# A change to a kernel

A Trainium2 kernel in Tile. Each change is traced through the code before it is run; then its result is given, and at the end why.

## The inputs

From the reference program:

~~~python
D_MODEL = 2048
BATCH = 1
SEQ = 256
DEPTH = 1
N_BRANCH = 4
BR_WIDTH = 512
LRU_BLOCKS = 8
LRU_BLOCK = BR_WIDTH // LRU_BLOCKS
LRU_CONV = 4
LRU_C = 8.0
ATT_GROUPS = ((128, 1), (512, 4), (2048, 16))
ATT_HEADS_PER_GROUP = 4
ATT_HEAD_DIM = BR_WIDTH // ATT_HEADS_PER_GROUP
ATT_HEADS = len(ATT_GROUPS) * ATT_HEADS_PER_GROUP
ATT_QKV = ATT_HEADS * ATT_HEAD_DIM
ATT_SPAN = 128
N_BUCKETS = 32
MAX_DISTANCE = 2048
NEG_INF = -1e30
RWKV_HEAD = 64
RWKV_HEADS = BR_WIDTH // RWKV_HEAD
DECAY_RANK = 64
ICLR_RANK = 64
RWKV_GN_EPS = 64e-5
RWKV_SHIFT_W = 3 * BR_WIDTH + DECAY_RANK + ICLR_RANK
CONF_KERNEL = 31
LN_EPS = 1e-5
ALPHA = (2.0 * DEPTH) ** 0.25
BETA = (8.0 * DEPTH) ** -0.25
IN_SPLITS = (
    BR_WIDTH, BR_WIDTH,
    ATT_QKV, ATT_QKV, ATT_QKV, BR_WIDTH,
    BR_WIDTH, BR_WIDTH, BR_WIDTH, DECAY_RANK, ICLR_RANK, BR_WIDTH,
    BR_WIDTH, BR_WIDTH, BR_WIDTH,
    N_BRANCH * D_MODEL,
)
D_IN = sum(IN_SPLITS)
_first_inputs = setup_inputs
~~~

The reference program's inputs, by name, type and shape:

~~~text
x: float32 [1, 256, 2048]
att_rel_bias: float32 [32, 12]
w_in: float32 [1, 2048, 18048]
b_in: float32 [1, 18048]
lru_conv_w: float32 [1, 4, 512]
lru_conv_b: float32 [1, 512]
lru_gate_a_w: float32 [1, 8, 64, 64]
lru_gate_a_b: float32 [1, 512]
lru_gate_x_w: float32 [1, 8, 64, 64]
lru_gate_x_b: float32 [1, 512]
lru_lambda: float32 [1, 512]
rwkv_mu: float32 [1, 1664]
rwkv_w0: float32 [1, 512]
rwkv_w_up: float32 [1, 64, 512]
rwkv_a0: float32 [1, 512]
rwkv_a_up: float32 [1, 64, 512]
rwkv_k_k: float32 [1, 512]
rwkv_k_a: float32 [1, 512]
rwkv_r_k: float32 [1, 8, 64]
rwkv_gn_g: float32 [1, 512]
rwkv_gn_b: float32 [1, 512]
conf_dw_w: float32 [1, 31, 512]
conf_dw_b: float32 [1, 512]
conf_ln_g: float32 [1, 512]
conf_ln_b: float32 [1, 512]
w_br: float32 [1, 4, 512, 2048]
w_out: float32 [1, 2048, 2048]
ln_g: float32 [1, 2048]
ln_b: float32 [1, 2048]
~~~

## The kernel

This version passes the check below.

~~~python
import math
from collections import deque
from contextlib import ExitStack
import numpy as np
import concourse.bass as bass
import concourse.tile as tile
from concourse import mybir
from concourse._compat import with_exitstack
F32 = mybir.dt.float32
F32R = mybir.dt.float32r
AF = mybir.ActivationFunctionType
ALU = mybir.AluOpType
AX = mybir.AxisListType
PSUM = bass.MemoryType.PSUM
DRAM = bass.MemoryType.DRAM
P = 128
T = 256
DM = 2048
KT = DM // P
KP = 2
BW = 512
NJ = BW // P
CH = 64
NCH = T // CH
ALPHA = 2.0 ** 0.25
DECAY = math.exp(-0.5)
NEG = -1e30
LRU_C = 8.0
AHEAD = 400
C_AX, C_AG, C_Q, C_K, C_V, C_BG = 0, 512, 1024, 2560, 4096, 5632
C_R, C_CK, C_CV, C_WA, C_CG = 6144, 6656, 7168, 7680, 7808
C_DV, C_DL, C_DG, C_M = 8320, 8832, 9344, 9856
PK_CONV, PK_CONVB, PK_GAB, PK_GXB, PK_LAM, PK_W0, PK_A0, PK_KK, PK_KA, PK_RK = 0, 4, 5, 6, 7, 8, 9, 10, 11, 12
PK_GNG, PK_GNB, PK_DWB, PK_CG, PK_CB, PK_DW = 13, 14, 15, 16, 17, 18
N_PK = 49
CS_ID, CS_MASK, CS_SCAN, CS_HS, CS_BLK, CS_ONE, CS_X0 = 0, 128, 256, 512, 544, 672, 800
N_CS = 1312
DISTANCES = ((127, 1, 129), (3, 4, 64), (15, 16, 16))
N_HOT = 209
ONE_PASS = ((0, 512),), ((0, 512), (512, 256), (768, 256))
TWO_PASS = ((1536, 512), (1024, 512), (512, 512)), ((1536, 512), (1024, 512))
class Paced:
    def __init__(self, tc, engine):
        self.tc, self.engine, self.side = tc, engine, False
    def __getattr__(self, name):
        f = getattr(self.engine, name)
        def call(*a, **k):
            ins = f(*a, **k)
            if self.side:
                self.tc.keep_in_program_order(ins)
            return ins
        return call
@with_exitstack
def tile_hybrid(
    ctx, tc, x, x_t, w_in, b_col, b_row, pk, mu, gate_a, gate_x, w_up, rel, w_br, w_out, ln_g, ln_b,
    cst, bsel, hot, out,
):
    nc = tc.nc
    S, G, PE = nc.scalar, nc.gpsimd, nc.tensor
    V = Paced(tc, nc.vector)
    cp = ctx.enter_context(tc.tile_pool(name="cp", bufs=1))
    ap = ctx.enter_context(tc.tile_pool(name="ap", bufs=1))
    rp = ctx.enter_context(tc.tile_pool(name="rp", bufs=1))
    wp = ctx.enter_context(tc.tile_pool(name="wp", bufs=1))
    xp = ctx.enter_context(tc.tile_pool(name="xp", bufs=1))
    bp = ctx.enter_context(tc.tile_pool(name="bp", bufs=1))
    pss = ctx.enter_context(tc.tile_pool(name="pss", bufs=4, space=PSUM))
    psb = ctx.enter_context(tc.tile_pool(name="psb", bufs=4, space=PSUM))
    dp = ctx.enter_context(tc.tile_pool(name="dp", bufs=1, space=DRAM))
    def big(tag, bufs, name, dt=F32):
        pool = ap if tag in ("mx4", "tt") else xp if tag in ("yh", "yl") else bp
        return pool.tile([P, NJ, T], dt, tag=tag, name=name, bufs=bufs)
    def tt(name, dt=F32):
        return big("tt", 5, name, dt)
    def rk(name, dt=F32):
        return big("rk", 12, name, dt)
    def ra(name, shape, dt=F32):
        return bp.tile(shape, dt, tag="ra", name=name, bufs=6)
    def bank(name):
        return psb.tile([P, 512], F32, tag="pb", name=name)
    zero = ra("zero", [P, 512], mybir.dt.bfloat16)
    V.memset(zero, 0.0)
    idle = psb.tile([P, 512], F32, tag="pb", name="idle")
    for _ in range(9):
        PE.matmul(idle, zero[:, 0:P], zero, start=True, stop=True)
    x2 = xp.tile([P, KT, 2, T], F32R, tag="x2", name="x2")
    xh, xl = x2[:, :, 0, :], x2[:, :, 1, :]
    xr = x_t.rearrange("(k p) t -> p k t", p=P)
    def load(t, src):
        tc.keep_in_program_order(nc.sync.dma_start(t, src))
    def load_x(k, n):
        xs = rk("xs")[:, 0:n, :]
        load(xs, xr[:, k : k + n, :])
        return xs
    def split_x(xs, k, n):
        V.tensor_copy(xh[:, k : k + n, :], xs)
        V.tensor_tensor(xl[:, k : k + n, :], xs, xh[:, k : k + n, :].bitcast(F32), op=ALU.subtract)
    bc = cp.tile([P, 141], F32, name="bc")
    cs = cp.tile([P, CS_BLK], F32, name="cs")
    sums = cp.tile([P, CS_X0 - CS_BLK], F32R, name="sums")
    pkt = cp.tile([P, NJ, N_PK], F32, name="pkt")
    mut = cp.tile([P, 13], F32, name="mut")
    upt = cp.tile([P, BW], F32, name="upt")
    bd = []
    def load_parameters():
        for _ in range(4):
            yield pause()
        load(bc, b_col)
        load(mut, mu)
        yield pause()
        load(pkt, pk)
        yield pause()
        load(upt, w_up)
        yield pause()
        load(cs, cst[:, 0:CS_BLK])
        t = rk("sums_f").rearrange("p a b -> p (a b)")[:, 0 : CS_X0 - CS_BLK]
        load(t, cst[:, CS_BLK:CS_X0])
        V.tensor_copy(sums, t)
        yield pause()
        blocks = rk("blocks")
        V.memset(blocks, 0.0)
        bd.extend((blocks[:, :, 0:P], blocks[:, :, P:T]))
        for t, src in zip(bd, (gate_a, gate_x)):
            s4 = src.rearrange("(j e) i o -> i j e o", e=2)
            load(t[0:64, :, 0:64], s4[:, :, 0, :])
            load(t[64:128, :, 64:128], s4[:, :, 1, :])
            yield pause()
    ident = cs[:, CS_ID : CS_ID + P]
    mask = cs[:, CS_MASK : CS_MASK + P]
    blk = sums[:, 0:P]
    ones = sums[:, P : 2 * P]
    scanm = cs[:, CS_SCAN : CS_SCAN + T]
    hsel = cs[:, CS_HS : CS_HS + 32]
    eps_ln = cp.tile([P, 1], F32, name="eps_ln")
    V.memset(eps_ln, 1e-5)
    eps_gn = cp.tile([P, 1], F32, name="eps_gn")
    V.memset(eps_gn, 64e-5)
    def col(i, j):
        return pkt[:, j, i : i + 1]
    def bcol(c):
        return bc[:, c // P : c // P + 1]
    side = deque()
    credit = [0.0]
    def pump(budget):
        V.side = True
        credit[0] = min(credit[0], 0.0) + budget
        while side and credit[0] > 0:
            try:
                cost = next(side[0])
                credit[0] -= cost
            except StopIteration:
                side.popleft()
        V.side = False
    def pause():
        credit[0] = 0.0
        return 1.0
    def drain():
        pump(1e12)
    def fetch(src, c0, n, k, nk, queue=None):
        if nk == 1:
            raw = rk("raw1").rearrange("p a b -> p (a b)")[:, 0:n].rearrange("p (k n) -> p k n", k=1)
        else:
            raw = rp.tile([P, nk, n], F32, tag="raw", name="raw", bufs=4)
        ins = (queue or nc.sync).dma_start(raw, src[:, k : k + nk, c0 : c0 + n])
        if queue:
            tc.keep_in_program_order(ins)
        return raw
    def split(src, c0, n, k, nk, raw=None):
        raw = raw or fetch(src, c0, n, k, nk)
        h = wp.tile([P, nk, n], F32R, tag="wh", name="wh", bufs=3)
        l = wp.tile([P, nk, n], F32R, tag="wl", name="wl", bufs=3)
        with tc.high_priority(offset=AHEAD):
            S.copy(h, raw)
            V.tensor_tensor(l, raw, h.bitcast(F32), op=ALU.subtract)
        return h, l
    def pieces(nk, n):
        kn = KP * 512 // n
        return [(k, kn) for k in range(0, nk, kn)]
    w_in_r = w_in.rearrange("(k p) c -> p k c", p=P)
    w_br_r = w_br.rearrange("(k p) c -> p k c", p=P)
    w_out_r = w_out.rearrange("(k p) c -> p k c", p=P)
    def columns(n):
        ps = [pss.tile([P, 2, T], F32, tag="ps", name="ps") for _ in range((n // P + 1) // 2)]
        return [ps[j // 2][:, j % 2, :] for j in range(n // P)]
    def multiply(ps, h, l, k0, kn, nk, rh, rl, j0=0):
        for j in range(j0, len(ps)):
            for k in range(kn):
                kk = k0 + k
                for i, (w, r) in enumerate(((h, rh), (h, rl), (l, rh))):
                    PE.matmul(
                        ps[j],
                        w[:, k, (j - j0) * P : (j - j0 + 1) * P],
                        r[:, kk, :],
                        start=(kk == 0 and i == 0 and j % 2 == 0),
                        stop=(kk == nk - 1 and i == 2),
                        skip_group_check=True,
                    )
    def channel_major(src, nk, c0, n, rh, rl, budget):
        ps = columns(n)
        for k0, kn in pieces(nk, n):
            multiply(ps, *split(src, c0, n, k0, kn), k0, kn, nk, rh, rl)
            pump(budget * n * kn / (512 * KP))
        return ps
    def wide(c0, stream):
        ps = [pss.tile([P, 512], F32, tag="ps", name="ps") if stream else bank("psq") for _ in range(NJ)]
        for k0, kn in pieces(KT, 512):
            raw = fetch(w_in_r, c0, 512, k0, kn)
            h = [ra("wa", [P, 512], F32R) for _ in range(kn)]
            l = wp.tile([P, kn, 512], F32R, tag="wl", name="wl", bufs=3)
            with tc.high_priority(offset=AHEAD):
                for k in range(kn):
                    S.copy(h[k], raw[:, k, :])
                    V.tensor_tensor(l[:, k, :], raw[:, k, :], h[k].bitcast(F32), op=ALU.subtract)
            for j in range(NJ):
                for k in range(kn):
                    both = x2[:, k0 + k, :, :].rearrange("p a t -> p (a t)")
                    PE.matmul(ps[j], h[k][:, j * P : (j + 1) * P], both, start=(k0 + k == 0), stop=False, skip_group_check=True)
            for j in range(NJ):
                for k in range(kn):
                    PE.matmul(
                        ps[j][:, T:], l[:, k, j * P : (j + 1) * P], xh[:, k0 + k, :], start=False,
                        stop=(k0 + k == KT - 1), skip_group_check=True,
                    )
            pump(BUD)
        return ps
    def opening(cols, budget):
        pss_ = [columns(512) for _ in cols]
        todo = []
        for k0, kn in ((0, 1), (1, 1)) + tuple((k, KP) for k in range(2, KT, KP)):
            todo += [(k0, kn, n, q, T if k0 == 0 and n == 0 else 512) for n in range(2) for q in range(2 if k0 == 0 and n == 0 else 1)]
        def get(k0, kn, n, q, w):
            xs = load_x(k0, kn) if n == 0 and q == 0 else None
            return xs, fetch(w_in_r, cols[n] + q * w, w, k0, kn, S if kn == 1 and n == 0 else nc.sync)
        got = [get(*p) for p in todo[:5]]
        for i, (k0, kn, n, q, w) in enumerate(todo):
            if i >= len(got):
                got.append(get(*todo[i]))
            xs, raw = got[i]
            h, l = split(w_in_r, 0, w, k0, kn, raw)
            if xs is not None:
                split_x(xs, k0, kn)
            multiply(pss_[n][0 : 2 * q + w // P], h, l, k0, kn, KT, xh, xl, 2 * q)
            if n:
                pump(budget * kn)
        return pss_
    def by_token(h, l):
        return [lambda k, t, a=a: a[:, k, t * P : (t + 1) * P] for a in (h, l)]
    def row(src):
        return src.rearrange("(o n) -> o n", o=1).partition_broadcast(P)
    def token_major(src, nk, c0, lh, ll, budget, n=512):
        ps = [pss.tile([P, 512], F32, tag="ps", name="ps") for _ in range(2)]
        for k0, kn in pieces(nk, n):
            h, l = split(src, c0, n, k0, kn)
            for t in range(2):
                for k in range(kn):
                    kk = k0 + k
                    for i, (a, w) in enumerate(((lh, h), (ll, h), (lh, l))):
                        PE.matmul(
                            ps[t][:, 0:n],
                            a(kk, t),
                            w[:, k, :],
                            start=(kk == 0 and i == 0),
                            stop=(kk == nk - 1 and i == 2),
                        )
            pump(budget * n * kn / (512 * KP))
        return ps
    BUD = 1300.0
    def proj(c0, n=512):
        return channel_major(w_in_r, KT, c0, n, xh, xl, BUD)
    def silu_gate(c0, name):
        ps = proj(c0)
        g = tt(name)
        for j in range(NJ):
            b = bcol(c0 + j * P)
            S.activation(g[:, j, :], ps[j], AF.Sigmoid, bias=b)
            V.scalar_tensor_tensor(g[:, j, :], ps[j], b, g[:, j, :], op0=ALU.add, op1=ALU.mult)
        return g
    def gated(y, g, name):
        h = big("yh", 1, name + "h", F32R)
        l = big("yl", 1, name + "l", F32R)
        V.tensor_tensor(g, y, g, op=ALU.mult)
        S.copy(h, g)
        V.tensor_tensor(l, g, h.bitcast(F32), op=ALU.subtract)
        return h, l
    def softplus_neg(res):
        lam = pkt[:, :, PK_LAM]
        t = [cp.tile([P, NJ], F32, name=f"sp{i}") for i in range(6)]
        na, u, s, s2, q, sp = t
        res.append(sp)
        yield 0
        V.tensor_scalar(na, lam, -1.0, None, op0=ALU.mult)
        V.tensor_tensor(na, na, lam, op=ALU.min)
        S.activation(u, na, AF.Exp)
        V.tensor_scalar(s, u, 2.0, None, op0=ALU.add)
        V.reciprocal(s, s)
        V.tensor_tensor(s, s, u, op=ALU.mult)
        V.tensor_tensor(s2, s, s, op=ALU.mult)
        V.memset(q, 1.0 / 17)
        for n in (15, 13, 11, 9, 7, 5, 3, 1):
            V.tensor_tensor(q, q, s2, op=ALU.mult)
            V.tensor_scalar(q, q, 1.0 / n, None, op0=ALU.add)
        V.tensor_tensor(q, q, s, op=ALU.mult)
        V.tensor_scalar(sp, lam, -1.0, 0.0, op0=ALU.mult, op1=ALU.max)
        V.scalar_tensor_tensor(sp, q, 2.0, sp, op0=ALU.mult, op1=ALU.add)
        V.tensor_scalar(sp, sp, LRU_C, None, op0=ALU.mult)
        yield 2500
    def pad_tile(name):
        return ap.tile([P, NJ, 288], F32, tag="pad", name=name, bufs=1)
    def lru(ax, sps, res):
        (sp8,) = sps
        u = tt("u")
        for j in range(NJ):
            V.tensor_scalar(u[:, j, :], ax[:, j, :], col(PK_CONV + 3, j), col(PK_CONVB, j), op0=ALU.mult, op1=ALU.add)
            for back in range(1, 4):
                o = u[:, j, back:T]
                V.scalar_tensor_tensor(o, ax[:, j, 0 : T - back], col(PK_CONV + 3 - back, j), o, op0=ALU.mult, op1=ALU.add)
            yield 1300
        th = tt("th")
        gi = tt("gi")
        for j in range(NJ):
            ps = bank("psg")
            PE.matmul(ps[:, 0:T], bd[0][:, j, :], u[:, j, :], start=True, stop=True)
            PE.matmul(ps[:, T:], bd[1][:, j, :], u[:, j, :], start=False, stop=True, skip_group_check=True)
            S.activation(th[:, j, :], ps[:, 0:T], AF.Sigmoid, bias=col(PK_GAB, j))
            S.activation(gi[:, j, :], ps[:, T:], AF.Sigmoid, bias=col(PK_GXB, j))
            yield 0
        rd = tt("rd")
        rs = tt("rs")
        for j in range(NJ):
            V.tensor_scalar(th[:, j, :], th[:, j, :], sp8[:, j : j + 1], None, op0=ALU.mult)
        yield 800
        S.activation(rd, th, AF.Exp, scale=-1.0)
        S.activation(th, th, AF.Tanh, scale=0.5)
        V.tensor_scalar(rd, rd, 0.5, 0.5, op0=ALU.mult, op1=ALU.add)
        V.scalar_tensor_tensor(rs, th, 1.0, rd, op0=ALU.add, op1=ALU.mult)
        yield 1700
        V.scalar_tensor_tensor(rd, rs, 2.0, rd, op0=ALU.subtract, op1=ALU.mult)
        yield 1100
        V.tensor_scalar(rs, th, 1e-33, None, op0=ALU.max)
        S.activation(rs, rs, AF.Sqrt)
        V.tensor_tensor(u, gi, u, op=ALU.mult)
        yield 1700
        V.scalar_tensor_tensor(th, th, 1e17, rs, op0=ALU.mult, op1=ALU.min)
        yield 1100
        V.scalar_tensor_tensor(th, th, -2.0, rd, op0=ALU.mult, op1=ALU.mult)
        yield 1100
        V.tensor_tensor(u, u, th, op=ALU.mult)
        yield 1100
        V.tensor_scalar(rd, rd, -2.0, -1.0, op0=ALU.mult, op1=ALU.add)
        yield 600
        y = gi
        for j in range(NJ):
            V.tensor_tensor_scan(y[:, j, :], rd[:, j, :], u[:, j, :], 0.0, ALU.mult, ALU.add)
        yield 1400
        res.append(y)
    def parts(src, alloc):
        h, l = alloc("sh", F32R), alloc("sl", F32R)
        S.copy(h, src)
        V.tensor_tensor(l, src, h.bitcast(F32), op=ALU.subtract)
        return h, l
    def total(ps, hl):
        for j in range(NJ):
            for i, r in enumerate(hl):
                PE.matmul(ps[:, 0:T], ones, r[:, j, :], start=(j == 0 and i == 0), stop=(j == NJ - 1 and i == 1))
    def conformer(cu, res):
        acc = tt("acc")
        for w in range(31):
            for j in range(NJ):
                if w == 0:
                    V.tensor_scalar(acc[:, j, :], cu[:, j, 0:T], col(PK_DW, j), col(PK_DWB, j), op0=ALU.mult, op1=ALU.add)
                else:
                    V.scalar_tensor_tensor(
                        acc[:, j, :], cu[:, j, w : w + T], col(PK_DW + w, j), acc[:, j, :], op0=ALU.mult, op1=ALU.add
                    )
                yield 400
        ps = bank("psm")
        total(ps, parts(acc, tt))
        mean = bp.tile([P, T], F32, tag="s1", name="mean", bufs=4)
        S.activation(mean, ps[:, 0:T], AF.Copy, scale=1.0 / BW)
        V.tensor_tensor(acc, acc, mean[:, None, :].to_broadcast([P, NJ, T]), op=ALU.subtract)
        sq = tt("csq")
        S.activation(sq, acc, AF.Square)
        yield 1100
        ps = bank("psv")
        total(ps, parts(sq, tt))
        rstd = bp.tile([P, T], F32, tag="s1", name="rstd", bufs=4)
        S.activation(rstd, ps[:, 0:T], AF.Sqrt, bias=eps_ln, scale=1.0 / BW)
        V.reciprocal(rstd, rstd)
        V.tensor_tensor(acc, acc, rstd[:, None, :].to_broadcast([P, NJ, T]), op=ALU.mult)
        yield 1500
        for j in range(NJ):
            S.activation(sq[:, j, :], acc[:, j, :], AF.Sigmoid, bias=col(PK_CB, j), scale=col(PK_CG, j))
            V.tensor_scalar(acc[:, j, :], acc[:, j, :], col(PK_CG, j), col(PK_CB, j), op0=ALU.mult, op1=ALU.add)
        V.tensor_tensor(acc, acc, sq, op=ALU.mult)
        yield 1900
        res.append(acc)
    def group_sum(hl, name):
        ps = [bank(name) for _ in range(2)]
        for j in range(NJ):
            for i, r in enumerate(hl):
                PE.matmul(
                    ps[j // 2][:, (j % 2) * T : (j % 2) * T + T],
                    blk,
                    r[:, j, :],
                    start=(j % 2 == 0 and i == 0),
                    stop=(i == 1),
                    skip_group_check=True,
                )
        return [p.rearrange("p (j t) -> p j t", j=2) for p in ps]
    def head_rsqrt(src, name, floor=None, eps=None, scale=1.0):
        sel = rk("sel").rearrange("p a b -> p (a b)")
        G.dma_start(sel[0:8, 0:512], bsel)
        selr = rk("selr", F32R).rearrange("p a b -> p (a b)")
        V.tensor_copy(selr[0:8, 0:512], sel[0:8, 0:512])
        ps = bank(name)
        for j in range(NJ):
            PE.matmul(ps[0:8, 0:T], hsel[:, j * 8 : j * 8 + 8], src[:, j, :], start=(j == 0), stop=(j == NJ - 1))
        r8 = sel[0:8, 512 : 512 + T]
        if floor is None:
            S.activation(r8, ps[0:8, 0:T], AF.Sqrt, bias=eps[0:8], scale=scale)
        else:
            V.tensor_scalar(r8, ps[0:8, 0:T], floor, None, op0=ALU.max)
            S.activation(r8, r8, AF.Sqrt)
        V.reciprocal(r8, r8)
        yield 2400
        h8, l8 = selr[0:8, 512 : 512 + T], selr[0:8, 512 + T : 512 + 2 * T]
        V.tensor_copy(h8, r8)
        V.tensor_tensor(l8, r8, h8.bitcast(F32), op=ALU.subtract)
        yield 600
        out = [bank(name) for _ in range(2)]
        for j in range(NJ):
            for i, r in enumerate((h8, l8)):
                PE.matmul(
                    out[j // 2][:, (j % 2) * T : (j % 2) * T + T],
                    selr[0:8, j * P : (j + 1) * P],
                    r,
                    start=(j % 2 == 0 and i == 0),
                    stop=(i == 1),
                    skip_group_check=True,
                )
        yield [p.rearrange("p (j t) -> p j t", j=2) for p in out]
    def half(a, h):
        return a[64 * h : 64 * h + 64]
    def rwkv(craw, cwa, res):
        rkv = []
        for n in range(3):
            c = craw[n]
            d = rk("d")
            V.tensor_tensor(d[:, :, 1:T], c[:, :, 0 : T - 1], c[:, :, 1:T], op=ALU.subtract)
            V.tensor_scalar(d[:, :, 0:1], c[:, :, 0:1], -1.0, None, op0=ALU.mult)
            yield 1200
            for j in range(NJ):
                m = mut[:, n * NJ + j : n * NJ + j + 1]
                V.scalar_tensor_tensor(d[:, j, :], d[:, j, :], m, c[:, j, :], op0=ALU.mult, op1=ALU.add)
            yield 1300
            rkv.append(d)
        r, kx, vv = rkv
        wa = bp.tile([P, T], F32, tag="s1", name="wa", bufs=4)
        V.tensor_tensor(wa[:, 1:T], cwa[:, 0 : T - 1], cwa[:, 1:T], op=ALU.subtract)
        V.tensor_scalar(wa[:, 0:1], cwa[:, 0:1], -1.0, None, op0=ALU.mult)
        V.scalar_tensor_tensor(wa, wa, mut[:, 12:13], cwa, op0=ALU.mult, op1=ALU.add)
        S.activation(wa[0:64], wa[0:64], AF.Tanh)
        yield 700
        sg = rk("sg")
        a = rk("a")
        for j in range(NJ):
            ps = bank("pswa")
            PE.matmul(ps[:, 0:T], upt[0:64, j * P : (j + 1) * P], wa[0:64], start=True, stop=True)
            S.activation(sg[:, j, :], ps[:, 0:T], AF.Sigmoid, bias=col(PK_W0, j))
            ps = bank("pswa")
            PE.matmul(ps[:, 0:T], upt[64:128, j * P : (j + 1) * P], wa[64:128], start=True, stop=True)
            S.activation(a[:, j, :], ps[:, 0:T], AF.Sigmoid, bias=col(PK_A0, j))
            yield 0
        kk = rk("kk")
        for j in range(NJ):
            V.tensor_scalar(kk[:, j, :], kx[:, j, :], col(PK_KK, j), None, op0=ALU.mult)
        sq = rk("sq")
        S.activation(sq, kk, AF.Square)
        yield 900
        for ps in head_rsqrt(sq, "psn", floor=1e-24):
            if not isinstance(ps, list):
                yield ps
        for i in range(2):
            V.tensor_tensor(kk[:, 2 * i : 2 * i + 2, :], kk[:, 2 * i : 2 * i + 2, :], ps[i], op=ALU.mult)
            yield 600
        kc = rk("kc")
        for j in range(NJ):
            V.tensor_scalar(kc[:, j, :], a[:, j, :], -1.0, col(PK_KA, j), op0=ALU.add, op1=ALU.mult)
        V.scalar_tensor_tensor(kc, kc, 1.0, kx, op0=ALU.add, op1=ALU.mult)
        yield 2000
        bn = rk("bn")
        for j in range(NJ):
            V.scalar_tensor_tensor(bn[:, j, :], r[:, j, :], col(PK_RK, j), kc[:, j, :], op0=ALU.mult, op1=ALU.mult)
        yield 1300
        ps = group_sum(parts(bn, rk), "psbn")
        for i in range(2):
            V.tensor_tensor(bn[:, 2 * i : 2 * i + 2, :], ps[i], vv[:, 2 * i : 2 * i + 2, :], op=ALU.mult)
        yield 1200
        lc = rk("lc")
        for j in range(NJ):
            V.tensor_tensor_scan(lc[:, j, :], scanm, sg[:, j, :], 0.0, ALU.mult, ALU.add)
        yield 1400
        V.tensor_tensor(sg, lc, sg, op=ALU.subtract)
        S.activation(sg, sg, AF.Exp, scale=-DECAY)
        yield 1100
        pt = rk("pt")
        S.activation(pt, lc, AF.Exp, scale=-DECAY)
        S.activation(lc, lc, AF.Exp, scale=DECAY)
        V.tensor_tensor(a, kk, a, op=ALU.mult)
        yield 1100
        V.scalar_tensor_tensor(kk, kk, -1.0, sg, op0=ALU.mult, op1=ALU.mult)
        yield 1100
        V.tensor_tensor(r, r, pt, op=ALU.mult)
        yield 1100
        wt = []
        for c in range(NCH):
            w = rk("wt").rearrange("p a b -> p (a b)").rearrange("p (j e n) -> p j e n", j=NJ, e=2)
            ts = slice(c * CH, (c + 1) * CH)
            for h in range(2):
                S.copy(half(w, h)[:, :, h, 0:64], half(kk, h)[:, :, ts])
                S.copy(half(w, h)[:, :, h, 64:128], half(r, h)[:, :, ts])
            yield 0
            wt.append(w)
        bh, kh = a, kc
        V.tensor_tensor(bh, bh, lc, op=ALU.mult)
        yield 1100
        V.tensor_tensor(kh, kh, lc, op=ALU.mult)
        pc = bp.tile([P, NJ, NCH], F32, tag="pc", name="pc", bufs=1)
        V.tensor_copy(pc, pt.rearrange("p j (c t) -> p j c t", c=NCH)[:, :, :, CH - 1])
        yield 1200
        pcb = pc[:, :, :, None].to_broadcast([P, NJ, NCH, CH])
        scr1 = dp.tile([NCH, NJ, 2, CH, CH], F32, name="scr1")
        ab = []
        for c in range(NCH):
            ts = slice(c * CH, (c + 1) * CH)
            pab = bank("pab").rearrange("p (j n) -> p j n", j=NJ)
            pak = bank("pak").rearrange("p (j n) -> p j n", j=NJ)
            for j in range(NJ):
                for h in range(2):
                    rhs = half(wt[c], h)[:, j, h, :]
                    PE.matmul(half(pab, h)[:, j, :], half(bh, h)[:, j, ts], rhs, start=True, stop=True)
                    PE.matmul(half(pak, 1 - h)[:, j, :], half(kh, h)[:, j, ts], rhs, start=True, stop=True)
            t = ra("ab", [P, NJ, P])
            V.tensor_tensor(t, pab, mask[:, None, :].to_broadcast([P, NJ, P]), op=ALU.mult)
            for h in range(2):
                V.tensor_tensor(
                    half(wt[c], 1 - h)[:, :, h, :],
                    half(pak, 1 - h),
                    half(mask, 1 - h)[:, None, :].to_broadcast([64, NJ, P]),
                    op=ALU.mult,
                )
            for h in range(2):
                G.dma_start(scr1[c, :, h].rearrange("j s t -> s j t"), half(t, h)[:, :, 0:64])
            yield 1900
            ab.append(t)
        al = rk("al").rearrange("p a b -> p (a b)").rearrange("p (s t) -> p s t", s=32)
        s1 = scr1.rearrange("c j e s t -> (c j e) s t")
        for b in range(2):
            for u in range(2):
                q = 2 * b + u
                G.dma_start(al[32 * q : 32 * q + 32], s1[:, 32 * b : 32 * b + 32, 32 * b : 32 * b + 32])
        V.memset(al.rearrange("p s t -> p (s t)")[:, 0 : 32 * 32 : 33], 1.0)
        xw = rk("xw").rearrange("p a b -> p (a b)")
        xs_ = xw[:, 0:512].rearrange("p (c i) -> p c i", c=16)
        G.dma_start(xw[:, 0:512], cst[:, CS_X0 : CS_X0 + 512])
        tm = xw[:, 512:1024].rearrange("p (c i) -> p c i", c=16)
        yield 100
        for i in range(1, 32):
            V.tensor_tensor(
                tm[:, :, 0 : i + 1],
                al[:, 0 : i + 1, i][:, None, :].to_broadcast([P, 16, i + 1]),
                xs_[:, :, 0 : i + 1],
                op=ALU.mult,
            )
            V.tensor_reduce(xs_[:, :, i], tm[:, :, 0 : i + 1], axis=AX.X, op=ALU.add)
            yield 400 + 34 * i
        xu = rk("xu").rearrange("p a b -> p (a b)")
        V.tensor_copy(xu[0:64, 0:512].rearrange("p (i c) -> p i c", i=32), xs_[0:64].rearrange("p c i -> p i c"))
        scr2 = dp.tile([2, 2, NCH * NJ, 2, 16, 32], F32, name="scr2")
        scr3 = dp.tile([2, NCH * NJ, 2, 32, 16], F32, name="scr3")
        G.dma_start(scr2.rearrange("b u q e c i -> (b u q e) (c i)"), xw[:, 0:512])
        G.dma_start(scr3.rearrange("u q e i c -> (u q e) (i c)"), xu[0:64, 0:512])
        xt = rk("xt").rearrange("p a b -> p (a b)").rearrange("p (q t) -> p q t", q=16)
        x11 = rk("x11").rearrange("p a b -> p (a b)")[:, 0:512].rearrange("p (q t) -> p q t", q=16)
        for h in range(2):
            V.memset(xt[64 * h + 32 : 64 * h + 64, :, 0:32], 0.0)
            for u in range(2):
                for b in range(2):
                    p0 = 64 * h + 32 * b + 16 * u
                    G.dma_start(xt[p0 : p0 + 16, :, 32 * b : 32 * b + 32], scr2[b, u, :, h].rearrange("q c i -> c q i"))
                G.dma_start(x11[64 * h : 64 * h + 32, :, 16 * u : 16 * u + 16], scr3[u, :, h].rearrange("q i c -> i q c"))
        yield 500
        pp = bank("pp").rearrange("p (q t) -> p q t", q=16)
        p1 = xu[:, 512:1024].rearrange("p (q t) -> p q t", q=16)
        for c in range(NCH):
            for j in range(NJ):
                for h in range(2):
                    lo, hi = slice(64 * h, 64 * h + 32), slice(64 * h + 32, 64 * h + 64)
                    PE.matmul(
                        pp[hi, c * NJ + j, :], ab[c][lo, j, 32:64], x11[lo, c * NJ + j, :], start=True, stop=True,
                        tile_position=(64 * h, 64 * h + 32),
                    )
        for h in range(2):
            hi = slice(64 * h + 32, 64 * h + 64)
            S.copy(p1[hi], pp[hi])
        yield 0
        pp = bank("pp2").rearrange("p (q t) -> p q t", q=16)
        for q in range(NCH * NJ):
            for h in range(2):
                lo, hi = slice(64 * h, 64 * h + 32), slice(64 * h + 32, 64 * h + 64)
                PE.matmul(
                    pp[lo, q, :], p1[hi, q, :], xt[hi, q, 32:64], start=True, stop=True,
                    tile_position=(64 * h + 32, 64 * h),
                )
        for h in range(2):
            lo = slice(64 * h, 64 * h + 32)
            S.copy(xt[lo, :, 32:64], pp[lo])
        yield 0
        sv = [rk("sv").rearrange("p a b -> p (a b)").rearrange("p (c j e n) -> p c j e n", c=2, j=NJ, e=2) for _ in range(2)]
        for m in range(2):
            pv = bank("pv").rearrange("p (j n) -> p j n", j=NJ)
            for j in range(NJ):
                PE.transpose(pv[:, j, :], vv[:, j, m * P : (m + 1) * P], ident)
            ph = pv.rearrange("p j (e n) -> p (j e) n", e=2)
            m8 = bp.tile([P, 2 * NJ], F32, tag="m8", name="m8", bufs=2)
            V.tensor_reduce(m8, ph, axis=AX.X, op=ALU.add)
            V.tensor_scalar(m8, m8, -1.0 / 64, None, op0=ALU.mult)
            vc = ra("vc", [P, NJ, P])
            V.tensor_tensor(
                vc.rearrange("p j (e n) -> p (j e) n", e=2), ph, m8[:, :, None].to_broadcast([P, 2 * NJ, CH]), op=ALU.add
            )
            yield 1300
            for c in range(2):
                src = half(vc, c)
                S.copy(sv[m][64:128, c, :, 0, :], src[:, :, 0:64])
                S.copy(sv[m][0:64, c, :, 1, :], src[:, :, 64:128])
            yield 0
        for h in range(2):
            V.memset(half(sv[0], h)[:, 0, :, h, :], 0.0)
        wy = rk("wy")
        for c in range(NCH):
            s = sv[c // 2][:, c % 2]
            bks = ra("bks", [P, NJ, 2, CH])
            for i, t in enumerate((bh, kh)):
                V.tensor_tensor(bks[:, :, i, :], t[:, :, c * CH : (c + 1) * CH], pcb[:, :, c, :], op=ALU.mult)
            pt_ = bank("pbk").rearrange("p (j n) -> p j n", j=NJ)
            for j in range(NJ):
                PE.transpose(pt_[:, j, :], bks[:, j, :, :].rearrange("p a b -> p (a b)"), ident)
            bk = ra("bk", [P, NJ, 2, CH])
            S.copy(bk[:, :, 0, :], pt_[:, :, 0:64])
            S.copy(bk[64:128, :, 1, :], pt_[0:64, :, 64:128])
            S.copy(bk[0:64, :, 1, :], pt_[64:128, :, 64:128])
            yield 0
            pu = bank("pu").rearrange("p (j n) -> p j n", j=2 * NJ)
            for j in range(NJ):
                for h in range(2):
                    PE.matmul(half(pu, h)[:, j, :], wt[c][:, j, h, 0:64], s[:, j, h, :], start=True, stop=True)
            us = bp.tile([P, NJ, CH], F32, tag="s1", name="us", bufs=4)
            V.tensor_copy(us, pu[:, 0:NJ, :])
            py = bank("py").rearrange("p (j n) -> p j n", j=2 * NJ)
            for j in range(NJ):
                for h in range(2):
                    PE.matmul(
                        half(py, h)[:, j, :], s[:, j, h, :], wt[c][:, j, h, 64:128], start=(j == 0), stop=False,
                        skip_group_check=True,
                    )
            if c < NCH - 1:
                sd = bp.tile([P, NJ, CH], F32, tag="s1", name="sd", bufs=4)
                for h in range(2):
                    V.tensor_tensor(
                        half(sd, h), half(s, h)[:, :, h, :],
                        half(pc, h)[:, :, c : c + 1].to_broadcast([64, NJ, CH]), op=ALU.mult,
                    )
            yield 1000
            psa = bank("psa").rearrange("p (j n) -> p j n", j=2 * NJ)
            for j in range(NJ):
                for h in range(2):
                    PE.matmul(
                        half(psa, h)[:, j, :], half(xt, h)[:, c * NJ + j, :], half(us, h)[:, j, :], start=True, stop=True
                    )
            for h in range(2):
                V.tensor_copy(half(s, h)[:, :, h, :], half(psa, h)[:, 0:NJ, :])
            yield 700
            if c < NCH - 1:
                pst = bank("pst").rearrange("p (j n) -> p j n", j=2 * NJ)
                for j in range(NJ):
                    for h in range(2):
                        PE.matmul(half(pst, h)[:, j, :], bk[:, j, h, :], s[:, j, h, :], start=True, stop=True)
                sn = sv[(c + 1) // 2][:, (c + 1) % 2]
                for h in range(2):
                    V.tensor_tensor(half(sn, h)[:, :, h, :], half(pst, h)[:, 0:NJ, :], half(sd, h), op=ALU.add)
            for j in range(NJ):
                for h in range(2):
                    PE.matmul(
                        half(py, h)[:, j, :], half(s, h)[:, j, h, :], half(ab[c], h)[:, j, 64:128], start=False, stop=True,
                        skip_group_check=True,
                    )
            S.copy(wy[:, :, c * CH : (c + 1) * CH], py[:, 0:NJ, :])
            yield 700
        sq = rk("sq2")
        S.activation(sq, wy, AF.Square)
        yield 1200
        for ps in head_rsqrt(sq, "psvar", eps=eps_gn, scale=1.0 / 64):
            if not isinstance(ps, list):
                yield ps
        for i in range(2):
            V.tensor_tensor(wy[:, 2 * i : 2 * i + 2, :], wy[:, 2 * i : 2 * i + 2, :], ps[i], op=ALU.mult)
            yield 600
        for j in range(NJ):
            V.tensor_scalar(wy[:, j, :], wy[:, j, :], col(PK_GNG, j), col(PK_GNB, j), op0=ALU.mult, op1=ALU.add)
        yc = tt("yc")
        V.tensor_tensor(yc, wy, bn, op=ALU.add)
        yield 1900
        res.append(yc)
    frow = [dp.tile([4, 384], F32, name=f"frow{g}") for g in range(3)]
    fscr = [dp.tile([P, 4, 384], F32, name=f"fscr{g}") for g in range(3)]
    def bias_rows():
        rl = cp.tile([32, 12], F32, name="rl")
        load(rl, rel)
        ht = ra("ht", [32, N_HOT])
        load(ht, hot)
        for _ in range(4):
            yield pause()
        k = 0
        for g, (first, step, n) in enumerate(DISTANCES):
            hm = ra("hm", [4, 384])
            V.memset(hm, NEG)
            ps = bank("psf")
            tc.keep_in_program_order(
                PE.matmul(ps[0:4, 0:n], rl[:, 4 * g : 4 * g + 4], ht[:, k : k + n], start=True, stop=True)
            )
            V.tensor_copy(hm[:, first : first + (n - 1) * step + 1 : step], ps[0:4, 0:n])
            G.dma_start(frow[g], hm)
            G.dma_start(fscr[g], frow[g][None, :, :].to_broadcast([P, 4, 384]))
            k += n
            yield 600
    def bias_tiles():
        hb = []
        for g in range(3):
            f0 = fscr[g][:, :, :]
            t = rk("hb")
            G.dma_start(t, bass.AP(f0.tensor, f0.offset + P - 1, [[4 * 384 - 1, P], [384, 4], [1, T]]))
            hb.append(t)
        return hb
    def attention(qt, kt, vt, hb, res):
        scale = P ** -0.5
        y = tt("yb")
        for h in range(4):
            p0 = ra("p0", [P, 3, T])
            p1 = ra("p1", [P, 3, P])
            for q in range(2):
                w = P * (q + 1)
                lg = ra("lg", [P, 3, T])
                for g in range(3):
                    ps = bank("psl")
                    PE.matmul(ps[:, 0:w], qt[g][:, h, q * P : (q + 1) * P], kt[g][:, h, 0:w], start=True, stop=True)
                    V.scalar_tensor_tensor(
                        lg[:, g, 0:w], ps[:, 0:w], scale, hb[g][:, h, T - w : T], op0=ALU.mult, op1=ALU.add
                    )
                yield 1000
                mx = bp.tile([P, 1], F32, tag="mx", name="mx", bufs=4)
                V.tensor_reduce(mx, lg[:, :, 0:w], axis=AX.XY, op=ALU.max, negate=True)
                dn = bp.tile([P, 1], F32, tag="dn", name="dn", bufs=4)
                S.activation(lg[:, :, 0:w], lg[:, :, 0:w], AF.Exp, bias=mx, accum_out=dn)
                V.reciprocal(dn, dn)
                V.tensor_scalar(lg[:, :, 0:w], lg[:, :, 0:w], dn, None, op0=ALU.mult)
                yield 1300
                ps = bank("pst0")
                for g in range(3):
                    PE.transpose(ps[:, g * P : (g + 1) * P], lg[:, g, 0:P], ident)
                S.copy(p0[:, :, q * P : (q + 1) * P], ps[:, 0 : 3 * P].rearrange("p (g k) -> p g k", g=3))
                if q:
                    ps = bank("pst1")
                    for g in range(3):
                        PE.transpose(ps[:, g * P : (g + 1) * P], lg[:, g, P:T], ident)
                    V.tensor_copy(p1, ps[:, 0 : 3 * P].rearrange("p (g k) -> p g k", g=3))
                yield 200
            po = bank("po")
            for g in range(3):
                PE.matmul(po[:, 0:T], vt[g][:, 0, h * P : (h + 1) * P], p0[:, g, :], start=(g == 0), stop=False, skip_group_check=True)
            for g in range(3):
                PE.matmul(po[:, P:T], vt[g][:, 1, h * P : (h + 1) * P], p1[:, g, :], start=False, stop=(g == 2), skip_group_check=True)
            S.copy(y[:, h, :], po[:, 0:T])
            yield 0
        res.append(y)
    mixed = [big("mx4", 4, f"mixed{c}").rearrange("p a b -> p (a b)").rearrange("p (t n) -> p t n", t=2) for c in range(4)]
    mhl = []
    def merge(n, yh, yl, first, last):
        for c in range(4):
            c0 = C_M + n * DM + c * 512
            bias = bp.tile([P, 512], F32, tag="bm", name="bm", bufs=2)
            load(bias, row(b_row[c0 : c0 + 512]))
            ps = token_major(w_in_r, KT, c0, *by_token(xh, xl), BUD)
            gs = []
            for t in range(2):
                g = bp.tile([P, 512], F32, tag="mg", name="mg", bufs=2)
                V.tensor_tensor(g, ps[t], bias, op=ALU.add)
                S.activation(g, g, AF.Sigmoid)
                gs.append(g)
            if last and c == 3:
                m2 = xp.tile([P, KT, 2, T], F32R, tag="x2", name="m2")
                mhl.extend(m2[:, :, i, :] for i in range(2))
                side.extend(channels(i) for i in range(3))
            pb = token_major(w_br_r[:, n * NJ : (n + 1) * NJ, :], NJ, c * 512, *by_token(yh, yl), BUD)
            for t in range(2):
                m = mixed[c][:, t, :]
                if first:
                    V.tensor_tensor(m, pb[t], gs[t], op=ALU.mult)
                else:
                    V.tensor_tensor(gs[t], pb[t], gs[t], op=ALU.mult)
                    V.tensor_tensor(m, m, gs[t], op=ALU.add)
        if last:
            side.append(channels(3))
    def channels(c):
        mh, ml = mhl
        for b in range(2):
            js = slice(4 * c + 2 * b, 4 * c + 2 * b + 2)
            ps = bank("pm").rearrange("p (j t) -> p j t", j=2)
            for j in range(2):
                for t in range(2):
                    PE.transpose(
                        ps[:, j, t * P : (t + 1) * P], mixed[c][:, t, (2 * b + j) * P : (2 * b + j + 1) * P], ident
                    )
            S.copy(mh[:, js, :], ps)
            V.tensor_tensor(ml[:, js, :], ps, mh[:, js, :].bitcast(F32), op=ALU.subtract)
            yield 400
    sps = []
    side.append(load_parameters())
    side.append(softplus_neg(sps))
    side.append(bias_rows())
    def biased(t, c0, ps):
        for j in range(NJ):
            S.activation(t[:, j, :], ps[j], AF.Identity, bias=bcol(c0 + j * P))
        return t
    def shifted(c0, name):
        return biased(rk(name), c0, proj(c0))
    ya, yb, yc, yd = [], [], [], []
    cu = pad_tile("cu")
    V.memset(cu[:, :, 0:30], 0.0)
    ps, pd = opening((C_AX, C_DL), BUD)
    ax = biased(rk("ax"), C_AX, ps)
    for j in range(NJ):
        S.activation(cu[:, j, 30 : 30 + T], pd[j], AF.Sigmoid, bias=bcol(C_DL + j * P))
    side.append(lru(ax, sps, ya))
    ps = proj(C_DV)
    for j in range(NJ):
        o = cu[:, j, 30 : 30 + T]
        V.scalar_tensor_tensor(o, ps[j], bcol(C_DV + j * P), o, op0=ALU.add, op1=ALU.mult)
    side.append(conformer(cu, yd))
    craw = [shifted(C_R, "cr")]
    cwa = bp.tile([P, T], F32, tag="s1", name="cwa", bufs=4)
    ps = proj(C_WA, 128)
    S.activation(cwa, ps[0], AF.Identity, bias=bcol(C_WA))
    craw += [shifted(C_CK, "ck"), shifted(C_CV, "cv")]
    side.append(rwkv(craw, cwa, yc))
    def finish(gen_res):
        while not gen_res:
            pump(1)
    ga = silu_gate(C_AG, "ga")
    finish(ya)
    yha = gated(ya[0], ga, "ya")
    merge(0, *yha, True, False)
    gd = silu_gate(C_DG, "gd")
    finish(yd)
    yhd = gated(yd[0], gd, "yd")
    merge(3, *yhd, False, False)
    finish(yc)
    gc = silu_gate(C_CG, "gc")
    yhc = gated(yc[0], gc, "yc")
    qk = []
    for i in range(6):
        c0 = C_Q + i * 512
        t = rk("qt" if i < 3 else "kt")
        pairs = 0 < i < 5
        ps = wide(c0, i % 2) if pairs else proj(c0)
        for j in range(NJ):
            S.activation(t[:, j, :], ps[j][:, T:] if pairs else ps[j], AF.Identity, bias=bcol(c0 + j * P))
            if pairs:
                V.tensor_tensor(t[:, j, :], t[:, j, :], ps[j][:, 0:T], op=ALU.add)
        qk.append(t)
    qt, kt = qk[0:3], qk[3:6]
    vt = []
    for g in range(3):
        bv = ra("bv", [P, 512])
        G.dma_start(bv, row(b_row[C_V + g * 512 : C_V + (g + 1) * 512]))
        ps = token_major(w_in_r, KT, C_V + g * 512, *by_token(xh, xl), BUD)
        t = rk("vt").rearrange("p a b -> p (a b)").rearrange("p (t n) -> p t n", t=2)
        for i in range(2):
            V.tensor_tensor(t[:, i, :], ps[i], bv, op=ALU.add)
        vt.append(t)
    hb = bias_tiles()
    side.append(attention(qt, kt, vt, hb, yb))
    gb = silu_gate(C_BG, "gb")
    merge(2, *yhc, False, False)
    finish(yb)
    yhb = gated(yb[0], gb, "yb")
    drain()
    merge(1, *yhb, False, True)
    z = [[tt("z").rearrange("p a b -> p (a b)") for _ in range(2)] for _ in range(2)]
    for t in range(2):
        for i in range(2):
            G.dma_start(z[t][i], x[t * P : (t + 1) * P, i * 1024 : (i + 1) * 1024])
    lng = [big("mx4", 4, "lng").rearrange("p a b -> p (a b)") for _ in range(2)]
    lnb = [big("mx4", 4, "lnb").rearrange("p a b -> p (a b)") for _ in range(2)]
    for i in range(2):
        G.dma_start(lng[i], row(ln_g[i * 1024 : (i + 1) * 1024]))
        G.dma_start(lnb[i], row(ln_b[i * 1024 : (i + 1) * 1024]))
    rows = []
    for i in range(2):
        r = rk("rows").rearrange("p a b -> p (a b)")[0:2, :]
        for q, src in enumerate((ln_g, ln_b)):
            G.dma_start(r[q : q + 1, :], src[i * 1024 : (i + 1) * 1024].rearrange("(o n) -> o n", o=1))
        rows.append(r)
    nb2 = [cp.tile([P, 2], F32, name=f"nb{t}") for t in range(2)]
    for t in range(2):
        V.memset(nb2[t], 1.0)
    st = [cp.tile([P, 5, 6], F32, name=f"st{t}") for t in range(2)]
    def mix(i):
        return lambda k, t: mhl[i][:, k, t * P : (t + 1) * P]
    def residual(t, c, c0, n, ps):
        zc = z[t][c0 // 1024][:, c0 % 1024 : c0 % 1024 + n]
        V.scalar_tensor_tensor(zc, zc, ALPHA, ps[:, 0:n], op0=ALU.mult, op1=ALU.add)
        V.bn_stats(st[t][:, c, :], zc)
    def cut(tiles, c0, n):
        return tiles[c0 // 1024][:, c0 % 1024 : c0 % 1024 + n]
    def store(t, c0, n, i):
        (nc.sync if i % 2 else S).dma_start(out[t * P : (t + 1) * P, c0 : c0 + n], cut(z[t], c0, n))
    def scaled(t):
        for c0, n in ONE_PASS[t]:
            V.tensor_tensor(cut(z[t], c0, n), cut(z[t], c0, n), cut(lng, c0, n), op=ALU.mult)
    rstds = []
    def norm(t):
        mv = cp.tile([P, 2], F32, name=f"mv{t}")
        V.bn_aggr(mv, st[t])
        nm = cp.tile([P, 1], F32, name=f"nm{t}")
        V.tensor_scalar(nm, mv[:, 0:1], -1.0, None, op0=ALU.mult)
        rstd = cp.tile([P, 1], F32, name=f"rstd{t}")
        rstds.append(rstd)
        S.activation(rstd, mv[:, 1:2], AF.Sqrt, bias=eps_ln)
        for i, (c0, n) in enumerate(TWO_PASS[t]):
            zc = cut(z[t], c0, n)
            V.scalar_tensor_tensor(zc, zc, nm, cut(lng, c0, n), op0=ALU.add, op1=ALU.mult)
            if i == 0:
                V.reciprocal(rstd, rstd)
                V.tensor_tensor(nb2[t][:, 0:1], nm, rstd, op=ALU.mult)
            V.scalar_tensor_tensor(zc, zc, rstd, cut(lnb, c0, n), op0=ALU.mult, op1=ALU.add)
            store(t, c0, n, i)
            if t and not i:
                ended(0, shift(0))
    def shift(t):
        ps = bank("pn")
        PE.transpose(ps[0:2, 0:P], nb2[t], ident)
        lt = bp.tile([P, T], F32, tag="s1", name="lt", bufs=4)[0:2, 0:P]
        S.copy(lt, ps[0:2, 0:P])
        r = []
        for c0, n in ONE_PASS[t]:
            ps = bank("pn")
            PE.matmul(ps[:, 0:n], lt, cut(rows, c0, n), start=True, stop=True)
            r.append(ps)
        return r
    def ended(t, ps):
        for i, (c0, n) in enumerate(ONE_PASS[t]):
            zc = cut(z[t], c0, n)
            V.scalar_tensor_tensor(zc, zc, rstds[t], ps[i][:, 0:n], op0=ALU.mult, op1=ALU.add)
            store(t, c0, n, i + t)
    lasth = [rk("lasth", F32R) for _ in range(4)]
    lastl = [rk("lastl", F32R) for _ in range(4)]
    for i, (c0, n) in enumerate(((0, 512), (512, 512), (1024, 512), (1536, 256))):
        ps = token_major(w_out_r, KT, c0, mix(0), mix(1), BUD, n)
        for t in range(2):
            residual(t, i, c0, n, ps[t])
    for k in range(0, KT, 4):
        raw = rp.tile([P, 4, T], F32, tag="raw", name="raw", bufs=4)
        nc.sync.dma_start(raw, w_out_r[:, k : k + 4, DM - T :])
        S.copy(lasth[k // 4], raw)
        V.tensor_tensor(lastl[k // 4], raw, lasth[k // 4].bitcast(F32), op=ALU.subtract)
    V.side = True
    for t in range(2):
        scaled(t)
    for t in range(2):
        ps = pss.tile([P, 512], F32, tag="ps", name="ps")
        for k in range(KT):
            for i, (a, w) in enumerate(((0, lasth), (1, lasth), (0, lastl))):
                PE.matmul(ps[:, 0:T], mix(a)(k, t), w[k // 4][:, k % 4, :], start=(k == 0 and i == 0), stop=(k == KT - 1 and i == 2))
        residual(t, 4, DM - T, T, ps)
        norm(t)
    ended(1, shift(1))
    V.side = False
def _constants():
    cs = np.zeros((P, N_CS), np.float32)
    p = np.arange(P)
    cs[p, CS_ID + p] = 1.0
    s = p % 64
    t = np.arange(64)
    cs[:, CS_MASK : CS_MASK + 64] = s[:, None] < t[None, :]
    cs[:, CS_MASK + 64 : CS_MASK + 128] = s[:, None] <= t[None, :]
    cs[:, CS_BLK : CS_BLK + P] = (p[:, None] // 64) == (p[None, :] // 64)
    cs[:, CS_ONE : CS_ONE + P] = 1.0
    cs[:, CS_SCAN : CS_SCAN + T] = np.arange(T) % CH != 0
    head = 2 * np.arange(NJ)[None, :] + (p // 64)[:, None]
    hsel = (head[:, :, None] == np.arange(8)).astype(np.float32)
    cs[:, CS_HS : CS_HS + 32] = hsel.reshape(P, 32)
    bsel = np.ascontiguousarray(hsel.transpose(2, 1, 0)).reshape(8, BW)
    u = (p // 32) % 2
    cs[:, CS_X0 :] = (16 * u[:, None, None] + np.arange(16)[None, :, None] == np.arange(32)[None, None, :]).reshape(P, 512)
    hot = np.zeros((32, N_HOT), np.float32)
    k = 0
    for first, step, n in DISTANCES:
        for i in range(n):
            d = 255 - (first + step * i)
            if d < 16:
                b = d
            else:
                b = min(31, 16 + int(np.int32(np.log(np.float64(d) / 16) / math.log(2048 / 16) * 16)))
            hot[b, k] = 1.0
            k += 1
    return cs, bsel, hot
_OUT = (1, 256, 2048)
def _arrays(i):
    f = {k: np.asarray(v)[0] if k != "att_rel_bias" else np.asarray(v) for k, v in i.items()}
    rows = [f["lru_conv_w"]]
    for k in (
        "lru_conv_b", "lru_gate_a_b", "lru_gate_x_b", "lru_lambda", "rwkv_w0", "rwkv_a0", "rwkv_k_k", "rwkv_k_a",
        "rwkv_r_k", "rwkv_gn_g", "rwkv_gn_b", "conf_dw_b", "conf_ln_g", "conf_ln_b",
    ):
        rows.append(f[k].reshape(1, BW))
    rows.append(f["conf_dw_w"])
    pk = np.concatenate(rows, 0).reshape(N_PK, NJ, P).transpose(2, 1, 0)
    cs, bsel, hot = _constants()
    a = {
        "x": f["x"],
        "x_t": f["x"].T,
        "w_in": f["w_in"],
        "b_col": f["b_in"].reshape(-1, P).T,
        "b_row": f["b_in"],
        "pk": pk,
        "mu": f["rwkv_mu"].reshape(-1, P).T,
        "gate_a": f["lru_gate_a_w"],
        "gate_x": f["lru_gate_x_w"],
        "w_up": np.concatenate([f["rwkv_w_up"], f["rwkv_a_up"]], 0),
        "rel": f["att_rel_bias"],
        "w_br": f["w_br"].reshape(-1, DM),
        "w_out": f["w_out"],
        "ln_g": f["ln_g"],
        "ln_b": f["ln_b"],
        "cst": cs,
        "bsel": bsel,
        "hot": hot,
    }
    return {k: np.ascontiguousarray(v) for k, v in a.items()}
def kernel(**inputs):
    import concourse.bacc as bacc
    from concourse.bass_utils import run_bass_kernel_spmd
    nc = bacc.Bacc("TRN2", target_bir_lowering=False, num_devices=1)
    arrays, args = {}, []
    for name, a in _arrays(inputs).items():
        arrays[f"in_{name}"] = a
        args.append(nc.dram_tensor(f"in_{name}", a.shape, mybir.dt.from_np(a.dtype), kind="ExternalInput").ap())
    out = nc.dram_tensor("out_0", (T, DM), F32, kind="ExternalOutput").ap()
    with tile.TileContext(nc, schedule_with_timeline_sim=True) as tc:
        tile_hybrid(tc, *args, out)
    r = run_bass_kernel_spmd(nc, [arrays], core_ids=[0])
    return r.results[0]["out_0"].reshape(_OUT)
~~~

## The check

Each version is built for the chip and then run in the instruction-level simulator with its race detector on. The run must end, and the outputs must be finite and agree with the reference within bounds. A version can fail by a data race, a semaphore race, a deadlock, NaN or inf, wrong values, a read of memory that it has not written, or a refusal by the build. The simulator fills memory that was never written with NaN and refuses most reads of bytes that still belong to an earlier tile. Tile gives a tile its slot at its first write; tiles of one tag take their slots in the order in which the code first writes them, while other ready work may be reordered; a deadlock over slots is found when the kernel is built.

## Change 1, to the kernel above

~~~diff
--- before.py
+++ after.py
@@ -783,6 +783,8 @@
             S.copy(y[:, h, :], po[:, 0:T])
             yield 0
         res.append(y)
+    identr = cp.tile([P, P], F32R, name="identr")
+    V.tensor_copy(identr, ident)
     mixed = [big("mx4", 4, f"mixed{c}").rearrange("p a b -> p (a b)").rearrange("p (t n) -> p t n", t=2) for c in range(4)]
     mhl = []
     def merge(n, yh, yl, first, last):
@@ -815,14 +817,23 @@
         mh, ml = mhl
         for b in range(2):
             js = slice(4 * c + 2 * b, 4 * c + 2 * b + 2)
-            ps = bank("pm").rearrange("p (j t) -> p j t", j=2)
-            for j in range(2):
-                for t in range(2):
-                    PE.transpose(
-                        ps[:, j, t * P : (t + 1) * P], mixed[c][:, t, (2 * b + j) * P : (2 * b + j + 1) * P], ident
-                    )
-            S.copy(mh[:, js, :], ps)
-            V.tensor_tensor(ml[:, js, :], ps, mh[:, js, :].bitcast(F32), op=ALU.subtract)
+            src = mixed[c][:, :, 2 * b * P : (2 * b + 2) * P]
+            h = ra("th", [P, 2, 2 * P], F32R)
+            l = ra("tl", [P, 2, 2 * P], F32R)
+            S.copy(h, src)
+            V.tensor_tensor(l, src, h.bitcast(F32), op=ALU.subtract)
+            for a, m in ((h, mh), (l, ml)):
+                ps = bank("pm").rearrange("p (j t) -> p j t", j=2)
+                for j in range(2):
+                    for t in range(2):
+                        PE.matmul(
+                            ps[:, j, t * P : (t + 1) * P], a[:, t, j * P : (j + 1) * P], identr,
+                            start=(j == 0 and t == 0), stop=True, skip_group_check=True,
+                        )
+                if a is h:
+                    S.copy(m[:, js, :], ps)
+                else:
+                    V.tensor_copy(m[:, js, :], ps)
             yield 400
     sps = []
     side.append(load_parameters())
~~~

### Trace

1. The diff, hunk by hunk.
 - Hunk 1 adds `identr`, a `[128,128]` F32R tile in pool `cp` (512 bytes per partition, own name, one slot). It also adds `V.tensor_copy(identr, ident)` at the body level of `tile_hybrid`, just before `mixed` is made.
 - Hunk 2 rewrites the body of `channels(c)`. `src` is a view of `mixed[c]`, and `th` and `tl` are new F32R tiles on tag `ra` (6 slots). Two `pm` banks are taken per `b`, from tag `pb` (4 slots). The transposes become F32R matmuls against `identr`, and `mh` and `ml` are filled from the two banks.

2. Space, in bytes per partition.
 - `ap`: `mx4` 4×4096, `tt` 5×4096 and `pad` 4608 make 41472.
 - `rp`: 4×4096 = 16384. `wp`: 6×4096 = 24576.
 - `xp`: `x2` 32768 plus `yh` and `yl` 8192 = 40960.
 - `bp`: `rk` 12×4096 = 49152, `ra` 6×3072 = 18432 (its largest tiles are `p0` and `lg`, 3·256·4), `s1` 4096, `bm` 4096, `mg` 4096, and small ones padded to 32 bytes: 64+64+128+128 = 384. That makes 80256.
 - `cp` before the change, padded: 576+2176+1024+800+64+2048+64+192+64+64+256+192 = 7520.
 - The sum is 211168. With `identr` it is 211680. The Trainium skill's SBUF page gives about 208 KiB usable, so about 1,200 bytes remain. `th` and `tl` are 2·256·4 = 2048 each and do not enlarge the `ra` slot. Space closes.

3. `ra` slots in `channels`. Per `b`, `th` and then `tl` are first written, by `S.copy(h, src)` and the subtraction. Each is last read by its own four matmuls. The eight calls (c = 0..3, b = 0..1) make 16 tiles over 6 slots, and each release depends only on PE work that follows the same tile's writes. The older `ra` users in attention are done, because `drain()` runs before the last `merge`. No cycle is seen.

4. `pm` banks. Each bank is 2·256·4 = 2048 bytes, one whole bank. The first matmul (j=0, t=0) has `start=True` and clears the bits of the whole bank. The other three have `start=False`, cover disjoint 128-column ranges with clear bits, and so overwrite. Each matmul writes all 128 partitions, so the four ranges fill the bank. The Trainium skill's PSUM page states this clear-then-overwrite rule per bank and quadrant, and it covers the sequence.

5. Indices. `src = mixed[c][:, :, 2*b*P : (2*b+2)*P]` has shape [128, 2, 256]. For b=1, j=1, t=1 the stationary operand is `l[:, 1, 128:256]`, equal to `mixed[c][:, 1, 384:512]`. The old line read `(2*b+j)*P = 384` to 512 at t=1, the same columns. The matmul gives `a.T @ identr`, the transpose, into tokens t·128 onward of channel j. The copies go to `m[:, js, :]` of shape [128,2,256], which matches `ps`. Both matmul operands are F32R, written with rounding by ScalarE or VectorE. The arithmetic closes provided `identr` holds the identity.

6. Who writes what `identr` is made from? `ident = cs[:, CS_ID : CS_ID + P]` is a view of `cs`, columns 0 to 127. The definition `cs = cp.tile([P, CS_BLK], F32, name="cs")` writes nothing. A search for writers of `cs` finds one line: `load(cs, cst[:, 0:CS_BLK])`, inside `load_parameters()`. Is that line run before the new copy?

7. `load_parameters` contains `yield`, so a call only builds a generator. Its body moves only when `pump` executes `next(side[0])`. The generator is made and queued by `side.append(load_parameters())`, which stands after `channels` and hence after the new lines. In the order of the Python trace:
 - `zero`, `idle`, `x2`, `bc`, `cs`, `eps_ln` and `eps_gn` are made; `eps_ln` and `eps_gn` get memsets, `cs` gets nothing.
 - the `def` lines run without executing their bodies; `frow` and `fscr` are DRAM tiles.
 - `identr` is made, and `V.tensor_copy(identr, ident)` is traced here.
 - `mixed` and `mhl` are made, and `side.append(load_parameters())` follows.
 - `opening((C_AX, C_DL), BUD)` calls `pump` on its first trip with `n` = 1. The generator yields four `pause()` values first, then loads `bc` and `mut`, `pkt` and `upt`, and only after that `cs`.
 So the read of `cs` is traced well before its only write.

8. Could scheduling turn this round? Tile builds its dependencies from access history in program order. At the copy, `cs` has no earlier write, so no read-after-write edge exists. The later DMA into `cs` is a write after a read and is made to wait for the copy, not the reverse. No other line writes `identr`, so a later correct copy never replaces it. Moreover, `cs` takes a slot at its first write, and at the copy no write has happened.

9. Do the old users of `ident` share this? The transposes in `rwkv`, `attention` and the old `channels` sit in generators queued after `load_parameters` in `side`, so their reads were traced after the load. The new copy is not inside a generator, and that difference exposes it.

10. Weighing. Space, slots, banks and indices close. The copy of `ident` reads all 128×128 words of `cs` with no preceding write on any schedule. The simulator has NaN there, or the bytes belong to no written tile. NaN reaching the output through `identr`, `mh` and `ml` would be the later form of the same fault, and a refusal by the build over a tile without a slot is a smaller possibility. The forecast is a first failure at the read of unwritten memory.

Verdict before the run: it reads memory that it has not written, or goes out of bounds (chance of passing: 3 in 100).

### Result

The version read memory that it had not written, or went out of bounds.

~~~text
RuntimeError: Attempt to read data for sbuf tensor cs_95 (id: 9) accessed memory that's uninitialized
~~~

## Trying a fix

Steps 6 to 8 found it: the uninitialized tensor `cs_95` is `cs`, read through `ident` by `V.tensor_copy(identr, ident)` before the generator's `load(cs, cst[:, 0:CS_BLK])` is traced. The copy has to follow that load, inside `load_parameters()`, which runs ahead of every `channels` generator.

~~~diff
--- before.py
+++ after.py
@@ -117,4 +117,5 @@
         load(t, cst[:, CS_BLK:CS_X0])
         V.tensor_copy(sums, t)
+        V.tensor_copy(identr, ident)
         yield pause()
         blocks = rk("blocks")
@@ -785,5 +786,4 @@
         res.append(y)
     identr = cp.tile([P, P], F32R, name="identr")
-    V.tensor_copy(identr, ident)
     mixed = [big("mx4", 4, f"mixed{c}").rearrange("p a b -> p (a b)").rearrange("p (t n) -> p t n", t=2) for c in range(4)]
     mhl = []
~~~

The copy now has the DMA into `cs` as its earlier writer, and both `ident` and `identr` are bound before the first `pump`. The space total of 211680 bytes is unchanged. The new copy holds VectorE's program order only behind a load, as the copy to `sums` beside it does. What remains untested is the F32R matmul path with `th`, `tl` and two `pm` banks; halves already rounded should pass an identity unchanged, so a pass is likely. Chance of passing: 88 in 100.

The patched version passed the check.

The run confirms that tracing `V.tensor_copy(identr, ident)` behind `load(cs, cst[:, 0:CS_BLK])` ends the uninitialized read, and that the F32R path in `channels` stays within bounds; the patched version was not run on a chip. The patch cures the fault and gives up no part of the change. VectorE takes the copy early, where it waits for the DMA into `cs`; a body line just after `drain()` would also serve.

## Why change 1 failed

By the message and the check's text, this read of memory never written is refused. Tile takes its dependencies in program order, so a write traced later can only be held behind the read.

By the code a chip would be harmed too (not run): `identr` would hold whatever bytes were in `cs`, nothing rewrites it, and every transpose in `channels` would use it. In the kernel before change 1, `ident` was read only in generators queued behind `load_parameters()` and in the late `shift`.

The trace in hindsight. Steps 6 and 7 decided it, and step 8 rightly ruled out rescheduling.

Step 3 is false twice. "The eight calls" is four calls of `channels`, with two passes of `b` each; its 16 tiles are right. "each release depends only on PE work" is wrong for `th`, which `V.tensor_tensor(l, src, h.bitcast(F32), op=ALU.subtract)` also reads; its conclusion of no cycle still holds.

Step 5 is false where it calls `l[:, 1, 128:256]` equal to `mixed[c][:, 1, 384:512]`: `l` holds only `src` less `h` at those columns. Its match of the columns still holds. Step 9 leaves out `shift`, whose transpose reads `ident` outside any generator and is safe because it is traced after `drain()`; what exposes the new copy is that it is traced before the load.

The space sum recounts to 211680 of about 208 KiB, leaving about 1,200. Step 10 left open a refusal by the build or NaN further on; the result settles that the build finished and the run stopped at the read itself. The patched version's pass also supports the closures on space, slots, banks and indices.

To carry over. When a change adds a read of a tile whose write sits in a deferred generator, find what advances the generator past that write and check that the write is traced before the new read.
